# A change to a kernel

A Trainium2 kernel in raw Bass. Each change is traced through the code before it is run; then its result is given, and at the end why.

## The inputs

From the reference program:

~~~python
D_MODEL = 1024
BATCH = 1
SEQ = 2048
DEPTH = 1
CHUNK = 64
NORM_EPS = 1e-6
L2_EPS = 1e-6
CONV_WIDTH = D_MODEL // 2
CONV_K = 3
HGRN_HEADS = 4
HGRN_DK = 128
HGRN_DV = 128
HGRN_WIDTH = HGRN_HEADS * HGRN_DK
GDN_QK_HEADS = 4
GDN_V_HEADS = 8
GDN_DK = 128
GDN_DV = 128
GDN_CONV_K = 4
GDN_QK_WIDTH = GDN_QK_HEADS * GDN_DK
GDN_V_WIDTH = GDN_V_HEADS * GDN_DV
N_BRANCHES = 3
IN_SPLITS = (CONV_WIDTH, CONV_WIDTH, CONV_WIDTH, CONV_WIDTH,
             HGRN_WIDTH, HGRN_WIDTH, HGRN_HEADS * HGRN_DV, HGRN_HEADS * HGRN_DV,
             GDN_QK_WIDTH, GDN_QK_WIDTH, GDN_V_WIDTH, GDN_V_HEADS, GDN_V_HEADS, GDN_V_WIDTH,
             N_BRANCHES * D_MODEL)
IN_COLS = sum(IN_SPLITS)
MIN_F = 1e-30
kernel_name = "hybrid_conv_hgrn2_gdn_gated_merge"
_drawn_inputs = setup_inputs
def setup_inputs(seed: int = 0) -> dict:
    key = jax.random.key(seed)
    ks = jax.random.split(key, 16)
    f32 = jnp.float32
    nrm = lambda k, shape, scale: jax.random.normal(k, shape, f32) * scale
    dt = jnp.exp(jax.random.uniform(ks[7], (DEPTH, GDN_V_HEADS), f32, np.log(1e-3), np.log(1e-1)))
    return {
        "x": nrm(ks[0], (BATCH, SEQ, D_MODEL), 1.0),
        "norm_w": 1.0 + nrm(ks[1], (DEPTH, D_MODEL), 0.02),
        "w_in": nrm(ks[2], (DEPTH, D_MODEL, IN_COLS), D_MODEL ** -0.5),
        "b_gate": nrm(ks[3], (DEPTH, N_BRANCHES * D_MODEL), 0.1),
        "conv_a": nrm(ks[4], (DEPTH, CONV_K, CONV_WIDTH), CONV_K ** -0.5),
        "conv_c": nrm(ks[5], (DEPTH, GDN_CONV_K, 2 * GDN_QK_WIDTH + GDN_V_WIDTH), GDN_CONV_K ** -0.5),
        "a_log": jnp.log(jax.random.uniform(ks[6], (DEPTH, GDN_V_HEADS), f32, 1.0, 16.0)),
        "dt_bias": dt + jnp.log(-jnp.expm1(-dt)),
        "lower_bounds": nrm(ks[8], (DEPTH, HGRN_WIDTH), 0.5),
        "hgrn_norm_w": 1.0 + nrm(ks[9], (DEPTH, HGRN_DV), 0.02),
        "gdn_norm_w": 1.0 + nrm(ks[10], (DEPTH, GDN_DV), 0.02),
        "w_out_a": nrm(ks[11], (DEPTH, CONV_WIDTH, D_MODEL), CONV_WIDTH ** -0.5),
        "w_out_b": nrm(ks[12], (DEPTH, HGRN_HEADS * HGRN_DV, D_MODEL), (HGRN_HEADS * HGRN_DV) ** -0.5),
        "w_out_c": nrm(ks[13], (DEPTH, GDN_V_WIDTH, D_MODEL), GDN_V_WIDTH ** -0.5),
        "w_o": nrm(ks[14], (DEPTH, D_MODEL, D_MODEL), D_MODEL ** -0.5),
        "final_norm_w": 1.0 + nrm(ks[15], (D_MODEL,), 0.02),
    }
def setup_inputs(seed=0):
    import zlib
    import numpy as np
    out = dict(_drawn_inputs(seed))
    spreads = {}
    factors = {'norm_w': 3.089,
     'b_gate': 3.016,
     'hgrn_norm_w': 8.0,
     'gdn_norm_w': 8.0,
     'final_norm_w': 2.861}
    for name, (base, spread) in spreads.items():
        noise = np.random.default_rng([zlib.crc32(name.encode()), seed]).standard_normal(out[name].shape)
        drawn = base * np.exp(spread * noise) if base else spread * noise
        out[name] = __import__('jax').numpy.asarray(drawn.astype(out[name].dtype))
    for name, factor in factors.items():
        out[name] = (out[name] * factor).astype(out[name].dtype)
    return out
~~~

## The kernel

This version passes the check below. Parts that the changes do not touch are left out, as marked.

~~~python
from contextlib import ExitStack
import concourse.bass as bass
from concourse import mybir
F32 = mybir.dt.float32
F32R = mybir.dt.float32r
I32 = mybir.dt.int32
ALU = mybir.AluOpType
ACT = mybir.ActivationFunctionType
P = 128
LEVELS = P.bit_length() - 1
BLK = 512
EPS = 1e-6
# ... lines 13 to 16 left out
SILU_TABLES = "silu_and_others"
# ... lines 18 to 168 left out
def norm_and_transpose(nc, dm, io, keep, h_dram, front):
# ... lines 170 to 177 left out
    with ExitStack() as c:
        sb = lambda n, s, d=F32: c.enter_context(nc.sbuf_tensor(n, s, d))
# ... lines 180 to 202 left out
        raw_of = {P1: B11, P2: B21, P3: B22, P5: B11, P7: B12, P6: B22, P4: B21}
        highs = (P1, P2, P3, P5, P7, P6, P4)
        dve_lows = (P1, P2, P3, P5, P7, P6, P4)
        sums = {P5: 1, P7: 2, P6: 3, P4: 4}
# ... lines 207 to 211 left out
        with nc.Block() as block:
            @block.sync
            def _(sp):
# ... lines 215 to 218 left out
                def store(t):
                    sp.wait_ge(weighed, 2 * t + 2)
                    sp.dma_start(hd[:, :, t * P:(t + 1) * P], ht[:, t % HT, :, :]).then_inc(h_out[t % HT], 16)
# ... lines 222 to 225 left out
                for t in range(2, T):
                    load(t)
                    if t - XIN - 1 >= first:
                        store(t - XIN - 1)
# ... lines 230 to 232 left out
                for t in range(T - XIN - 1, T):
                    store(t)
# ... lines 235 to 244 left out
            def _(act):
# ... lines 246 to 261 left out
                def high(j):
                    if j in sums:
                        act.wait_ge(b_sum, sums[j])
                    else:
                        act.wait_ge(weighed, 2 * (per if j in (P1, P2) else first))
# ... lines 267 to 272 left out
                nc.scalar.preload_act_table_set(TABLES)
                after = {4: [lambda: high(P1)], 5: [lambda: high(P2)], 6: [lambda: keep_small(0)], 8: [lambda: high(P3)],
                         10: [lambda: high(P5), lambda: keep_small(1)], 11: [lambda: high(P7)], 12: [lambda: high(P6)],
                         13: [lambda: high(P4)], 14: [lambda: keep_small(2)]}
# ... lines 277 to 327 left out
            def _(dve):
# ... lines 329 to 344 left out
                def block_sum(j):
                    if j == P5:
                        dve.wait_ge(weighed, 2 * first)
                        dve.wait_ge(summed, first)
                        dve.wait_ge(b_low, dve_lows.index(P1) + 1)
                    elif j == P7:
                        dve.wait_ge(b_sum, sums[P5])
                    elif j == P6:
                        dve.wait_ge(b_low, dve_lows.index(P3) + 1)
                        dve.wait_ge(b_sum, sums[P7])
                    else:
                        dve.wait_ge(b_low, dve_lows.index(P2) + 1)
                        dve.wait_ge(b_sum, sums[P6])
                    of = lambda b: hraw[:, b, :, :]
                    to, a, b = {P5: (B11, B12, B11), P7: (B12, B22, B12), P6: (B22, B22, B11), P4: (B21, B21, B22)}[j]
# ... lines 360 to 369 left out
                after = {5: [lambda: low(P1)], 6: [lambda: low(P2)], 7: [lambda: table(0)], 8: [lambda: block_sum(P5)],
                         9: [lambda: block_sum(P7), lambda: low(P3)], 10: [lambda: block_sum(P6)], 11: [lambda: block_sum(P4), lambda: low(P5)],
                         12: [lambda: table(1), lambda: low(P7)], 13: [lambda: low(P6)], 14: [lambda: low(P4)], 15: [lambda: table(2)]}
# ... lines 373 to 395 left out
P1, P2, P3, P4, P5, P6, P7 = range(7)
# ... lines 397 to 402 left out
def project(nc, dm, io, keep, front, h_dram, s_dram, y_dram, g_dram):
# ... lines 404 to 406 left out
    SB, HK = dm.seq // (2 * BLK), K // 2
    pairs = []
    for sb in range(SB):
        for g in range(groups):
            v = 2 * g
            pairs += [(sb, g, "conv", (dm.c_q + g * P, dm.c_k + g * P), (tiles["q"] + g, tiles["k"] + g), (g, dm.qh + g)),
# ... lines 413 to 419 left out
        for n in range(0, 3 * K, 2):
            pairs.append((sb, n, "gate", (dm.gates + n * P, dm.gates + (n + 1) * P), (n, n + 1), None))
    N = len(pairs)
    assert N % SB == 0
    last_of = [sb * (N // SB) + N // SB - 1 for sb in range(SB)]
    kind = [x[2] for x in pairs]
    def before(p):
        return p - 1 if p > 0 and p - 1 not in last_of else None
    product_no, form_no = {}, {}
    for p in range(N):
        q = before(p)
        for of, j in ((p, P1), (q, P4), (p, P2), (q, P3), (p, P6), (p, P5), (p, P7)):
            if of is not None:
                product_no[of, j] = len(product_no) + 1
        if p in last_of:
            for j in (P4, P3):
                product_no[p, j] = len(product_no) + 1
    for p in range(-1, N):
        for of, j in ((p + 1, P1), (p, P4), (p + 1, P2), (p, P3), (p + 1, P6), (p + 1, P5), (p + 1, P7)):
# ... lines 439 to 462 left out
    with ExitStack() as c:
# ... lines 464 to 467 left out
        wh, wl = (lambda j: front["w0_high"][:] if j == P1 else wh_rest[:, w_at[j], :, :]), (
            lambda j: front["w0_low"][:] if j == P1 else wl_rest[:, w_at[j], :, :])
        w_at = {j: n for n, j in enumerate((P2, P3, P4, P5, P6, P7))}
# ... lines 471 to 489 left out
        w_in, b_in = [sem(f"w_in{i}") for i in range(2)], {n: sem("b_in_" + n) for n in ("b11", "b12", "b22", "b21", "b21_again", "b22_again")}
        high, low, prod = sem("high"), sem("low"), sem("prod")
        s_made = sem("s_made")
        m1_ready, u2_ready, u3_ready = sem("m1_ready"), sem("u2_ready"), sem("u3_ready")
        c11, c22, c12 = sem("c11"), sem("c22"), sem("c12")
        x_act, x_dve = sem("x_act"), sem("x_dve")
        b_high, b_low_pool, b_low_dve, b_sum = sem("b_high"), sem("b_low_pool"), sem("b_low_dve"), sem("b_sum")
        by_act, by_dve, conved, posted = sem("by_act"), sem("by_dve"), sem("conved"), sem("posted")
        exped, ranged, logged, z_silu = sem("exped"), sem("ranged"), sem("logged"), sem("z_silu")
        out_done = front["out_done"]
        keys_in, k1_in, hin_in, zin_in = sem("keys_in"), sem("k1_in"), sem("hin_in"), sem("zin_in")
        nil_made, nil_out, sq_made, sq_sum, rn_made, qk_made, la_made, gb_sum, dec_made, dm_made, kq_made, ak_made, aq_made = (
            sem(n) for n in ("nil_made", "nil_out", "sq_made", "sq_sum", "rn_made", "qk_made", "la_made", "gb_sum", "dec_made", "dm_made",
                             "kq_made", "ak_made", "aq_made"))
        ak_out, x_in, x_set, x_banked, x_step, xi_made, xi_out = (sem(n) for n in ("ak_out", "x_in", "x_set", "x_banked", "x_step", "xi_made", "xi_out"))
        x_steps = 2 * (SUB - 2)
        zeroed, step, masks_set, masks_cut = sem("zeroed"), sem("step"), sem("masks_set"), sem("masks_cut")
        tail_v, tail_a = sem("tail_v"), sem("tail_a")
        half = lambda p, u, k: raw[p % 2][:, u, HK * k:HK * k + HK, :]
        place = lambda p, j: {P1: half(p, 0, 0), P2: half(p, 0, 1), P4: half(p, 1, 1), P5: s1[:], P6: half(p, 0, 0),
                              P7: half(p, 1, 0), P3: half(p, 0, 1)}[j]
        of_unit = lambda p, u, t: craw[:, p % 2, u, 3 + t * BLK:3 + (t + 1) * BLK]
        wide = lambda t: t.rearrange("p (a b) n -> p a (b n)", b=2)
        lows_of = lambda j: bl[:, j, :, :].bitcast(F32)
        b_place = {"b11": work[:], "b12": lows_of(P2), "b22": lows_of(P6), "b21": lows_of(P5), "b21_again": lows_of(P4),
                   "b22_again": lows_of(P3)}
        b_free = {"b12": P2, "b22": P6, "b21": P5, "b21_again": P4, "b22_again": P3}
        b_block = {"b11": (0, 0), "b12": (0, 1), "b22": (1, 1), "b21": (1, 0), "b21_again": (1, 0), "b22_again": (1, 1)}
# ... lines 518 to 524 stand in the diff
        def halves(j):
            return (j[0], slice(HK // 2 * j[1], HK // 2 * (j[1] + 1))) if isinstance(j, tuple) else (j, slice(0, HK))
        def split_parts(j):
            of, k = halves(j)
            if of == P7:
                return t3[:], bh[:, of, k, :], bl[:, of, k, :]
            return form_place[of], wide(bh[:, of, :, :]), wide(bl[:, of, :, :])
        def slot(x):
            return ring[:, ring_no[x] % RING, :]
        def wait_slot(engine, x):
            n = ring_no[x] // RING
            if n > 0:
                engine.wait_ge(out_done[ring_no[x] % RING], 16 * n)
        def wait_c_free(engine, p, u, t):
            if p < 2:
                return
            if kind[p - 2] in ("silu", "gate"):
                if (u, t) != (1, 0):
                    engine.wait_ge(by_act, act_no[p - 2, u, t])
            else:
                engine.wait_ge(posted, posted_of.index(p - 2) + 1)
        begin = N // SB * (SB - 1) + 7 * groups
        assert kind[begin] == "gate" and kind[begin - 1] == "gated" and N - begin == 12
        def x_free(engine, p):
            if p in x_by_act:
                engine.wait_ge(x_act, x_by_act.index(p) + 1)
            else:
                engine.wait_ge(x_dve, x_by_dve.index(p) + 1)
        with nc.Block() as block:
            @block.sync
            def _(sp):
                def load_weights(p):
                    if p >= 2:
                        sp.wait_ge(low, form_no[p - 2, P3])
                    for u in range(2):
                        col = pairs[p][3][u]
                        sp.dma_start(raw[p % 2][:, u, :, :], io["w_in"][0, :, col:col + P].rearrange("(k p) c -> p k c", p=P)
                                     ).then_inc(w_in[p % 2], 16)
                def load_block(sb, n):
                    if n in b_free:
                        sp.wait_ge(prod, product_no[last_of[sb - 1], b_free[n]])
                    else:
                        sp.wait_ge(posted, len([p for p in posted_of if p <= last_of[sb - 1]]))
# ... lines 568 to 570 left out
                def store(x):
                    p, part, t = x
                    sb, g, _, _, to, _ = pairs[p]
                    if made_by_act(x):
                        sp.wait_ge(by_act, act_no[x])
                    else:
                        sp.wait_ge(by_dve, dve_no[x])
                    cut = slice((2 * sb + t) * BLK, (2 * sb + t + 1) * BLK)
                    if kind[p] == "gated":
                        dst = y_dram[g, :, cut]
                    elif kind[p] == "gate":
                        dst = g_dram[to[part], :, cut]
                    elif kind[p] == "forget":
                        dst = s_dram[{"v": to[1], "k": tiles["hk"] + g, "n": tiles["h_neg_g"] + g}[part], :, cut]
                    else:
                        dst = s_dram[to[part], :, cut]
                    sp.dma_start(dst, slot(x)).then_inc(out_done[ring_no[x] % RING], 16)
                def first_keys():
                    sp.wait_ge(posted, posted_of.index(begin - 1) + 1)
                    for r in range(RING):
                        sp.wait_ge(out_done[r], 16 * len([n for n in range(len(results)) if n % RING == r and results[n][0] <= last_of[0]]))
# ... lines 592 to 597 left out
                def first_blocks_out():
                    sp.wait_ge(ak_made, 2)
                    sp.dma_start(whole_blocks(begun["ak_dram"], V), begun["ak"]).then_inc(ak_out, 16)
                def first_blocks_in():
                    sp.wait_ge(ak_out, 16)
                    sp.wait_ge(prod, product_no[N - 1, P1])
                    sp.dma_start(begun["X"][:], diagonal_blocks(begun["ak_dram"], V)).then_inc(x_in, 16)
                def first_branch_tiles():
                    sp.wait_ge(prod, product_no[N - 1, P2])
                    sp.dma_start(begun["hin"][:, 0, :, :], s_dram[0:5 * dm.hh, :, 0:P].rearrange("t p n -> p t n")).then_inc(hin_in, 16)
                def second_keys():
                    sp.wait_ge(low, form_no[N - 1, P3])
                    sp.dma_start(begun["kin"], s_dram[tiles["q"]:tiles["q"] + 2 * dm.qh, :, P:2 * P].rearrange("t p n -> p t n")).then_inc(k1_in, 16)
                def first_values():
                    at = tiles["q"] + 2 * dm.qh
                    sp.wait_ge(prod, product_no[N - 1, P6])
                    sp.dma_start(begun["zin"][:, 0, :, :], s_dram[at:at + 2 * dm.vh, :, 0:P].rearrange("t p n -> p t n")).then_inc(zin_in, 16)
                def first_inverses_out():
                    sp.wait_ge(nil_out, 32)
                    for k, name in enumerate(("XI", "XT")):
                        sp.wait_ge(xi_made, k + 1)
                        sp.dma_start(diagonal_blocks(begun["inv_dram"][k], V), begun[name][:]).then_inc(xi_out, 16)
                load_weights(1)
                for p in range(N):
                    q = before(p)
                    own = [x for x in results if x[0] == q]
                    first = 2 if q is not None and kind[q] == "forget" else 0
# ... lines 625 to 635 stand in the diff
                            store(x)
                        load_block(sb, "b21_again")
                        store(late[2])
                        load_block(sb, "b22_again")
                        store(late[3])
                        continue
                    for x in own[:first]:
                        store(x)
                    if p + 2 < N:
                        load_weights(p + 2)
                    if p == N - 1:
                        first_blocks_out()
                        for x in own[:2]:
                            store(x)
                        first_blocks_in()
                        first_branch_tiles()
                        store(own[2])
                        second_keys()
                        store(own[3])
                        first_values()
                        first_inverses_out()
                        for x in results:
                            if x[0] == p:
                                store(x)
                        continue
                    for x in own[first:]:
                        store(x)
# ... lines 663 to 672 left out
            def _(pool):
# ... lines 674 to 680 left out
                def token_low(sb, j):
                    exact, high_, low_ = split_parts(j)
                    pool.wait_ge(b_high, len(b_order) * (sb - 1) + b_order.index(j) + 1)
                    nc.gpsimd.tensor_tensor(low_, exact, high_.bitcast(F32), ALU.subtract).then_inc(b_low_pool, 1)
                pool.sem_inc(low, 1)
                for j in (P2, P6, P5, P7):
                    low_part(0, j)
                for p in range(N):
                    for of, j in ((p + 1, P1), (p, P4), (p + 1, P2), (p, P3), (p + 1, P6), (p + 1, P5), (p + 1, P7)):
                        if of < N:
                            low_part(of, j)
                        if p - 1 in last_of and (of, j) == (p + 1, P5):
                            token_low(pairs[p][0], P3)
# ... lines 694 to 697 left out
                pool.wait_ge(low, form_no[N - 1, P3])
                fill_masks(pool, front["masks"], masks_set, masks_cut)
            @block.tensor
            def _(pe):
                def product(p, j, to, opens):
                    pe.wait_ge(low, form_no[p, j])
                    if p - 1 in last_of:
                        sb = pairs[p][0]
                        if sb > 0 and j in pool_lows:
                            pe.wait_ge(b_low_pool, len(pool_lows) * (sb - 1) + pool_lows.index(j) + 1)
                        elif sb > 0:
                            pe.wait_ge(b_low_dve, len(dve_lows) * (sb - 1) + dve_lows.index((P7, 1) if j == P7 else j) + 1)
# ... lines 710 to 714 left out
                def c21(p):
                    pe.wait_ge(u3_ready, p + 1)
                    product(p, P4, X[p % 2], False)
                def c12_last(p):
                    pe.wait_ge(c22, p + 1)
                    product(p, P3, Z[p % 2], False)
# ... lines 721 to 739 left out
                for p in range(N):
# ... lines 741 to 745 left out
                    product(p, P1, X[p % 2], True)
                    if q is not None:
# ... lines 748 to 750 left out
                    product(p, P2, Y[p % 2], True)
                    if q is not None:
                        c12_last(q)
                    pe.wait_ge(m1_ready, p + 1)
                    product(p, P6, X[p % 2], False)
                    if p >= 2:
                        pe.wait_ge(c12, p - 1)
                    product(p, P5, Z[p % 2], True)
                    pe.wait_ge(u2_ready, p + 1)
                    product(p, P7, X[p % 2], False)
                    if p in last_of:
# ... lines 762 to 764 left out
            def _(act):
                fn = nc.scalar.activation
                def high_part(p, j):
                    if p > 0:
                        act.wait_ge(prod, product_no[p - 1, j])
                    if j in (P1, P2, P4):
                        act.wait_ge(w_in[p % 2], 32 * (p // 2) + 32 * (p % 2))
                    else:
                        act.wait_ge(s_made, 4 * p + {P5: 1, P7: 2, P6: 3, P3: 4}[j])
                    fn(wh(j), place(p, j), ACT.Copy).then_inc(high, 1)
                def token_high(sb, j):
                    of, _ = halves(j)
                    exact, high_, _ = split_parts(j)
                    act.wait_ge(prod, product_no[last_of[sb - 1], of])
                    if of in of_block:
                        act.wait_ge(b_in[of_block[of]], 16 * sb)
                    else:
                        act.wait_ge(b_sum, len(sum_order) * (sb - 1) + sum_order.index(j) + 1)
                    fn(high_, exact, ACT.Copy).then_inc(b_high, 1)
                def squash(x, src):
# ... lines 785 to 787 left out
                    else:
                        at = rows["b_gate"] + pairs[x[0]][1] + x[1]
# ... lines 790 to 793 left out
                def from_x(q):
                    act.wait_ge(prod, product_no[q, P4])
# ... lines 796 to 821 left out
                def finish_early(q):
                    if kind[q] == "gate" and kind[q - 1] != "gate":
                        nc.scalar.preload_act_table_set(SIGMOID_TABLES)
# ... lines 825 to 828 left out
                    elif kind[q] == "forget":
                        nc.scalar.preload_act_table_set(TABLES)
# ... lines 831 to 839 left out
                def finish_late(q):
                    if kind[q] == "conv":
                        silu_conv((q, 1, 1))
                    elif kind[q] in ("silu", "gate"):
                        act.wait_ge(c12, q + 1)
                        squash((q, 0, 1), of_unit(q, 0, 1))
                    elif kind[q] == "forget":
                        exp_of(q, 1)
                    elif kind[q] == "gated":
                        silu_z(q, 1)
                def finish_last(q):
                    if kind[q] == "conv":
                        silu_conv((q, 0, 1))
                    elif kind[q] == "forget":
                        logs_of(q, 1)
                        nc.scalar.preload_act_table_set(SILU_TABLES)
# ... lines 856 to 859 left out
                def first_norms():
                    nc.scalar.preload_act_table_set(TABLES)
# ... lines 862 to 867 left out
                    nc.scalar.preload_act_table_set(SIGMOID_TABLES)
                def first_decays_between():
                    nc.scalar.preload_act_table_set(TABLES)
# ... lines 871 to 874 left out
                    nc.scalar.preload_act_table_set(SIGMOID_TABLES)
# ... lines 876 to 886 left out
                for j in (P2, P6, P5, P7):
# ... lines 888 to 892 left out
                act.wait_ge(tail_a, 2)
                fn(z[:, 5, :], z[:, 4, :], ACT.Ln, bias=1.0).then_inc(tail_a, 1)
                nc.scalar.preload_act_table_set(SILU_TABLES)
                for p in range(N):
                    q, more = before(p), p + 1 < N
                    act.wait_ge(prod, product_no[p, P1])
                    if p > 0:
                        act.wait_ge(c11, p)
                    fn(m1[:], X[p % 2][:], ACT.Copy).then_inc(m1_ready, 1)
                    if more:
                        high_part(p + 1, P1)
                    if p in last_of and more:
                        token_high(pairs[p][0] + 1, P1)
                    if q is not None:
                        finish_early(q)
                        if q in x_by_act:
                            from_x(q)
                    high_part(p, P4)
                    if more:
                        high_part(p + 1, P2)
                    high_part(p, P3)
                    after_switch = p - 2 in last_of
                    if q is not None and not after_switch:
                        finish_mid(q)
                    if p in opening:
                        opening[p]()
                    act.wait_ge(prod, product_no[p, P6])
                    if p >= 2:
                        act.wait_ge(c12, p - 1)
                    fn(u2[:, p % 2, :], X[p % 2][:], ACT.Copy).then_inc(u2_ready, 1)
                    if more:
                        high_part(p + 1, P6)
                    if after_switch:
# ... lines 926 to 933 stand in the diff
                    act.wait_ge(prod, product_no[p, P7])
# ... lines 935 to 963 stand in the diff
                chain = [0]
                def link(ins):
                    chain[0] += 1
                    ins.then_inc(step, 1)
                    dve.wait_ge(step, chain[0])
                def token_sum(sb, j):
                    at, of_low = len(sum_order) * (sb - 1), lambda l: len(dve_lows) * (sb - 1) + dve_lows.index(l) + 1
                    of, k = halves(j)
                    if of == P5:
                        dve.wait_ge(b_in["b12"], 16 * sb)
                        dve.wait_ge(b_low_dve, of_low(P1))
                        x = tt(work[:], b_place["b12"], work[:], ALU.subtract)
                    elif of == P7:
                        if k.start == 0:
                            dve.wait_ge(b_in["b22"], 16 * sb)
                        else:
                            dve.wait_ge(b_low_dve, of_low((P7, 0)))
                        x = tt(t3[:], b_place["b22"][:, k, :], b_place["b12"][:, k, :], ALU.subtract)
                    elif of == P6:
                        dve.wait_ge(b_sum, at + sum_order.index(P5) + 1)
                        p = last_of[sb - 1] - 1
                        for x in results:
                            if x[0] == p:
                                dve.wait_ge(by_act, act_no[x])
                        x = tt(t2, wide(b_place["b22"]), wide(work[:]), ALU.subtract)
                    else:
                        dve.wait_ge(b_sum, at + sum_order.index(P6) + 1)
                        dve.wait_ge(b_in["b21_again"], 16 * sb)
                        for r in range(RING):
                            upto = [n for n in range(len(results)) if n % RING == r and results[n][0] <= last_of[sb - 1]]
                            dve.wait_ge(out_done[r], 16 * len(upto))
                        x = tt(wide(ring[:]), wide(b_place["b21_again"]), t2, ALU.subtract)
                    x.then_inc(b_sum, 1)
                def token_low(sb, j):
                    exact, high_, low_ = split_parts(j)
                    dve.wait_ge(b_high, len(b_order) * (sb - 1) + b_order.index(j) + 1)
                    if j in (P2, P6):
                        dve.wait_ge(b_sum, len(sum_order) * (sb - 1) + sum_order.index((P7, 1)) + 1)
                    elif j == P5:
                        dve.wait_ge(b_low_dve, len(dve_lows) * (sb - 1) + dve_lows.index(P2) + 1)
                    tt(low_, exact, high_.bitcast(F32), ALU.subtract).then_inc(b_low_dve, 1)
                def early_sums(p):
                    dve.wait_ge(w_in[p % 2], 32 * (p // 2) + 32 * (p % 2))
                    if p > 0:
                        dve.wait_ge(low, form_no[p - 1, P5])
# ... lines 1009 to 1012 left out
                def second_sum(p):
                    dve.wait_ge(low, form_no[p, P1])
                    tt(half(p, 0, 0), s1[:], half(p, 0, 0), ALU.subtract).then_inc(s_made, 1)
                def fourth_sum(p):
                    dve.wait_ge(low, form_no[p, P2])
                    dve.wait_ge(s_made, 4 * p + 3)
                    tt(half(p, 0, 1), half(p, 0, 1), half(p, 0, 0), ALU.subtract).then_inc(s_made, 1)
                def take_c11(p):
                    dve.wait_ge(prod, product_no[p, P2])
# ... lines 1022 to 1024 left out
                def take_c22(p):
                    dve.wait_ge(prod, product_no[p, P5])
# ... lines 1027 to 1035 left out
                def take_c12(p):
                    dve.wait_ge(prod, product_no[p, P3])
# ... lines 1038 to 1050 left out
                def tail(q, u, t, at):
                    if pairs[q][0] > 0 and t == 0:
                        link(nc.vector.tensor_copy(craw[:, q % 2, u, 0:3], tails[:, at, :]))
                    if pairs[q][0] == 0 and t == 1:
                        link(nc.vector.tensor_copy(tails[:, at, :], craw[:, q % 2, u, 2 * BLK:2 * BLK + 3]))
                def conv(q, u, t):
                    x, at = (q, u, t), pairs[q][5][u]
# ... lines 1058 to 1070 left out
                def forget_range(q, t):
                    e, g = of_unit(q, 0, t), pairs[q][1]
# ... lines 1073 to 1090 left out
                def taps_of(q, t):
                    if t == 0:
                        dve.wait_ge(prod, product_no[q, P4])
# ... lines 1094 to 1101 left out
                    g = pairs[q][1]
# ... lines 1103 to 1106 left out
                def gate_of(q, t):
# ... lines 1108 to 1111 left out
                    if t == 0:
                        dve.wait_ge(prod, product_no[q, P4])
# ... lines 1114 to 1131 left out
                def finish_late(q):
                    if kind[q] == "conv":
                        conv(q, 1, 1)
                        conv(q, 0, 1)
                    elif kind[q] == "forget":
                        forget_scan(q, 0)
                        forget_range(q, 1)
                    elif kind[q] == "taps":
                        taps_of(q, 1)
                    elif kind[q] == "gated":
                        gate_of(q, 1)
# ... lines 1143 to 1176 left out
                def first_an():
                    dve.wait_ge(low, form_no[N - 2, P3])
# ... lines 1179 to 1182 left out
                            dve.wait_ge(kq_made, g + 1)
                            tt(two(begun[name], g), free_ap(E[g][:, part, :], 0, [[2 * P, 2], [0, 2], [1, P]]), two(dec0, g), ALU.mult).then_inc(made, 1)
                def first_unit_diagonal():
                    dve.wait_ge(x_in, 16)
                    nc.vector.memset(free_ap(begun["X"][:], 0, [[SUB + 1, SUB]]), 1.0).then_inc(x_set, 1)
                def first_substitution():
                    dve.wait_ge(x_banked, 1)
                    for j in range(SUB - 2, 0, -1):
                        at, n = 2 * (SUB - 2 - j), SUB - 1 - j
                        if at > 0:
                            dve.wait_ge(x_step, at)
                        above, part = free_ap(inverse, j + 1, [[SUB, j], [1, n]]), begun["part"]
                        tt(part[:, 0:j, 0:n], free_ap(begun["X"][:], j, [[SUB, j], [0, n]]), free_ap(inverse, j * SUB + j + 1, [[0, j], [1, n]]),
                           ALU.mult).then_inc(x_step, 1)
                        dve.wait_ge(x_step, at + 1)
                        tt(above, above, part[:, 0:j, 0:n], ALU.add).then_inc(x_step, 1)
                opening = {begin + 1: first_constants, begin + 5: first_keys, begin + 7: first_weighted_decays, N - 1: first_unit_diagonal}
                dve.wait_ge(zeroed, 3)
                early_sums(0)
                decays_begun()
                second_sum(0)
                fourth_sum(0)
                for p in range(N):
                    if p == 1:
                        decays_ended()
                    q, more = before(p), p + 1 < N
                    if q is not None and before(q) is not None:
# ... lines 1210 to 1215 stand in the diff
                        second_sum(p + 1)
                    if not more:
                        first_an()
                    take_c11(p)
                    if p in opening:
                        opening[p]()
                    half_ends, sb = p in last_of and more, pairs[p][0] + 1
                    if half_ends:
                        token_low(sb, P1)
# ... lines 1225 to 1240 stand in the diff
                            finish_last(q)
                        finish_early(p)
                        finish_mid(p)
                        if half_ends:
                            token_sum(sb, (P7, 0))
# ... lines 1246 to 1260 stand in the diff
    tiles, H, Q, V = branch_tiles(dm), dm.hh, dm.qh, dm.vh
    assert H == 4 and Q == 4 and V == 8
    NH, NK, NZ = 5 * H, 2 * Q, 2 * V
    KH, QH, NG, VH, ZH = (tiles[k] for k in ("hk", "hq", "h_neg_g", "hv", "hz"))
    HOP = H * P
    last = P - 1
    win = dm.win
    NB = P // SUB
    hw, begun = keep["head_w"], front["begun"]
    ak_dram, inv_dram = begun["ak_dram"], begun["inv_dram"]
    with ExitStack() as c:
        sb = lambda n, s, d=F32: c.enter_context(nc.sbuf_tensor(n, s, d))
        masks = {**keep["masks"], **front["masks"]}
        hin, zin, kin = begun["hin"], begun["zin"], begun["kin"]
        la_t, db, rn = sb("la_t", [P, 2, V, P], F32R), sb("db", [P, V, P]), sb("rn", [P, 2, Q * P])
        W = sb("W", [P, V, P])
        inputs = sb("inputs", [P, 2, NH + NZ, P])
        col, neg_b = sb("col", [P, 3, win, V]), sb("neg_b", [P, win, V])
        la_parts = sb("la_parts", [P, 2, win, V], F32R)
        ones_r, later_r = sb("ones_r", [P, P], F32R), sb("later_r", [P, P], F32R)
        dec, eg, qkn, pairs = begun["dec"], begun["spare"], begun["qk"], begun["pairs"]
        sq = sb("sq", [P, 2, Q * P])
        ak_odd, aq_odd = sb("ak_odd", [P, V, P]), sb("aq_odd", [P, V, P])
        ak, aq = (lambda v: ak_odd[:] if v % 2 else begun["ak"]), (lambda v: aq_odd[:] if v % 2 else begun["aq"])
        X, XI, XT, part = (begun[n] for n in ("X", "XI", "XT", "part"))
        R, TT = sb("R", [P, V, P]), sb("T", [P, V, P])
        vt, kt = sb("vt", [P, V, P]), sb("kt", [P, Q, P])
# ... lines 1288 to 1328 left out
        with nc.Block() as block:
            @block.sync
            def _(sp):
# ... lines 1332 to 1343 left out
                def store(w):
                    u = w % 2
                    wait(sp, w, "y_h", 1)
                    sp.dma_start(y_dram[dm.wa:dm.wa + H, :, cut(w)].rearrange("t p n -> p t n"), yh[:, u, :, :]).then_inc(yh_out[u], 16)
                    wait(sp, w, "y_c", 2)
                    sp.dma_start(y_dram[dm.wa + H:dm.wa + H + V, :, cut(w)].rearrange("t p n -> p t n"), yc[:, u, :, :]).then_inc(yc_out[u], 16)
# ... lines 1350 to 1381 left out
                for w in range(win):
# ... lines 1383 to 1386 left out
                    if w > 0:
                        store(w - 1)
# ... lines 1389 to 1394 left out
                store(win - 1)
            @block.gpsimd
            def _(pool):
# ... lines 1398 to 1454 left out
                tt(pairs, keep["ident"][:], masks["upper"][:, 0, :], ALU.add).then_inc(pairs_set, 1)
# ... lines 1456 to 1739 left out
            def _(act):
                nc.scalar.preload_act_table_set(TABLES)
# ... lines 1742 to 1762 left out
                def level_exp(w, l):
                    wait(act, w, "dx_ready", l + 1)
                    more = w + 1 < win
# ... lines 1766 to 1770 left out
                    elif l == 2:
                        wait(act, w + 1, "eg_ready", 2) if more else wait(act, w, "kt_ready", 1)
                    elif l == 3:
                        wait(act, w + 1, "aq_ready", 2) if more else wait(act, w, "res", 8)
                    elif l == 4:
                        wait(act, w + 1, "eg_ready", 1) if more else wait(act, w, "hv_ready", 1)
# ... lines 1777 to 1892 left out
            def _(dve):
# ... lines 1894 to 1952 left out
                def pair_scores(w):
                    wait(dve, w - 1, "m_ho", 1)
                    wait(dve, w, "m_hs", 1)
                    tt(A[:], HB[0][:], free_ap(pairs, 0, [[0, H], [1, P]]), ALU.mult).then_inc(sems["h_pred"], 1)
# ... lines 1957 to 2057 left out
                for w in range(win):
                    v = w + 1
                    more = v < win
# ... lines 2061 to 2067 left out
                    if w > 0:
                        level_32(w)
                        if more:
# ... lines 2071 to 2073 left out
                        if more:
# ... lines 2075 to 2083 left out
                    if more:
                        unit_diagonal(v)
                    level_kq(w, 4)
                    if more:
# ... lines 2088 to 2092 left out
                    if more:
# ... lines 2094 to 2096 left out
                    if more:
                        substitute(v, (8, 7, 6, 5))
                    level_pred(w, 6)
                    if more:
                        substitute(v, (4, 3, 2, 1))
                    weigh_c(w)
                    if more:
# ... lines 2104 to 2106 left out
                    if more:
# ... lines 2108 to 2110 left out
def merge(nc, dm, io, keep, front, lead, y_dram, g_dram, out):
# ... lines 2112 to 2115 left out
    with ExitStack() as c:
        sb = lambda n, s, d=F32: c.enter_context(nc.sbuf_tensor("m_" + n, s, d))
# ... lines 2118 to 2145 left out
        with nc.Block() as block:
            @block.sync
            def _(sp):
# ... lines 2149 to 2168 left out
                def load_x(r):
                    if r >= 2:
                        sp.wait_ge(x_out[r % 2], 16 * (r // 2))
                    else:
                        sp.wait_ge(o_low, D)
                    sp.dma_start(xr[:, r % 2, :], io["x"][0, r * P:(r + 1) * P, :]).then_inc(x_in[r % 2], 16)
                def store(r):
                    sp.wait_ge(out_ready, r + 1)
                    sp.dma_start(out[0, r * P:(r + 1) * P, :], xr[:, r % 2, :]).then_inc(x_out[r % 2], 16)
                load_w(2)
                for u in range(2):
                    sp.wait_ge(yc_out[u], 16 * (R // 2))
                for k in range(2, 4):
                    load_y(0, k)
                load_w(3)
                for u in range(2):
                    sp.wait_ge(yh_out[u], 16 * (T * R // 2))
                    sp.wait_ge(yc_out[u], 16 * (T * R // 2))
                for b in range(3):
                    load_g(0, b)
                for n in range(D * T):
                    tb, d = n // D, n % D
                    opens = d == 0 and tb > 0
                    for i in range(2 if opens else 0, 4):
                        if 4 * (n + 1) + i < UNITS:
                            load_w(4 * (n + 1) + i)
                        if n > 0 and i == 0:
                            load_g(n, 1)
                        if n > 0 and i == 2 and not opens:
                            load_g(n, 2)
                    if n + 1 < D * T:
                        load_g(n + 1, 0)
                    if tb == 0:
                        for k in of_o[d]:
                            load_o(k)
                    if tb == 0 and d == 5:
# ... lines 2205 to 2210 stand in the diff
                            load_g(n + 1, 1)
# ... lines 2212 to 2220 stand in the diff
                            if r + 2 < T * R:
                                load_x(r + 2)
                for s in range(2):
                    sp.wait_ge(x_out[s], 16 * (T * R // 2))
            @block.gpsimd
            def _(pool):
                tt = nc.gpsimd.tensor_tensor
                def y_lows(tb, k):
                    for j in range(2):
                        pool.wait_ge(y_high, 8 * tb + 2 * k + j + 1)
                        cut = slice(4 * k + 2 * j, 4 * k + 2 * j + 2)
                        tt(yl(cut.start, cut.stop), raw(yl(cut.start, cut.stop)), raw(yh[:, cut, :]), ALU.subtract).then_inc(y_low, 1)
                def w_lows(u):
                    pool.wait_ge(w_high, u + 1)
                    tt(wl[:, u % SLOTS, :, :], wraw(u), raw(wh[:, u % SLOTS, :, :]), ALU.subtract).then_inc(w_low, 1)
                def block_start(tb):
                    for k in range(4):
                        if k < SLOTS:
                            w_lows(4 * D * tb + k)
                        y_lows(tb, k)
                for k in range(SLOTS):
                    w_lows(k)
                for tb in range(T):
                    for i in range(SLOTS, 4):
                        w_lows(4 * D * tb + i)
                    for d in range(D):
                        if d < D - 1:
# ... lines 2248 to 2252 left out
            def _(pe):
                def unit(tb, d, i):
# ... lines 2255 to 2271 left out
                    for a, (w, y) in enumerate(passes):
                        if w is wl:
# ... lines 2274 to 2414 left out
def hybrid_trunk(nc, io, out):
# ... lines 2416 to 2420 left out
    with ExitStack() as c:
        sb = lambda n, s, d=F32: c.enter_context(nc.sbuf_tensor(n, s, d))
# ... lines 2423 to 2435 left out
        with ExitStack() as f:
# ... lines 2437 to 2439 left out
            begun = {"qk": work[:, 0:2, :], "spare": heads(work[:, 2:4, :]), "dec": heads(t3[:]), "later": fresh[:, 0:P], "pairs": fresh[:, P:2 * P],
                     "ak": raw0[:, 0, :, :], "aq": raw0[:, 1, :, :], "kin": raw1[:, 1, :, :],
                     "zin": at("zin", [P, 2, 2 * dm.vh, P], base + P6 * form),
                     "hin": at("hin", [P, 2, 5 * dm.hh, P], base + (7 + P1) * form),
                     **{n: at(n, [dm.vh * P // SUB, SUB, SUB], base + P1 * form + 4 * SUB * SUB * i) for i, n in enumerate(("X", "XI", "XT", "part"))},
# ... lines 2445 to 2477 left out
~~~

## The check

Each version is built for the chip and then run in the instruction-level simulator with its race detector on. The run must end, and the outputs must be finite and agree with the reference within bounds. A version can fail by a data race, a semaphore race, a deadlock, NaN or inf, wrong values, a read of memory that it has not written, or a refusal by the build. The simulator fills memory that was never written with NaN and refuses most reads of bytes that still belong to an earlier tile. The race detector takes semaphore waits and drains, with what follows from them, as order. Queue order serves between TensorE's matmuls and transposes, except in the row-tile case below; on another engine it does not order a compute instruction's write after an earlier compute instruction's read, whatever the distance. It also counts as data races, when nothing orders them, two engines on one PSUM bank and 32-partition quadrant, reads included; two matmuls from different row tiles of one tiling mode into one bank and quadrant; and two Pool instructions in which different Q7 cores both read or both write the same 16 partitions, the cores being counted from each operand's start partition. A wait on an engine's compute instruction covers its earlier compute instructions. Most reads of SBUF or PSUM bytes last written under another tensor's name are refused, padding included.

## Change 1, to the kernel above

~~~diff
--- before.py
+++ after.py
@@ -518,7 +518,7 @@
         t2 = craw[:, 0, :, 3:3 + 2 * BLK]
         form_place = {P1: wide(work[:]), P5: wide(work[:]), P2: wide(lows_of(P5)), P6: t2, P4: wide(ring[:]), P3: wide(lows_of(P3))}
         of_block = {P1: "b11", P2: "b21", P3: "b22_again"}
-        b_order = (P1, P5, (P7, 0), P6, P2, (P7, 1), P4, P3)
+        b_order = (P1, P5, (P7, 0), P2, P6, (P7, 1), P4, P3)
         sum_order = (P5, (P7, 0), P6, (P7, 1), P4)
         pool_lows, dve_lows = (P3,), (P1, (P7, 0), P2, P6, P5, (P7, 1), P4)
         assert all((p - 1) % 2 == 0 and kind[p] == kind[p - 1] == "gate" for p in last_of)
@@ -625,11 +625,12 @@
                     if p in last_of and p + 1 < N:
                         sb, late = pairs[p][0] + 1, [x for x in results if x[0] == p]
                         load_block(sb, "b11")
-                        for x in own[:-1]:
+                        for x in own[:2]:
                             store(x)
                         load_block(sb, "b12")
+                        store(own[2])
                         load_block(sb, "b22")
-                        store(own[-1])
+                        store(own[3])
                         load_block(sb, "b21")
                         load_weights(p + 2)
                         for x in late[:2]:
@@ -926,8 +927,7 @@
                         finish_mid(q)
                     if p - 1 in last_of:
                         token_high(pairs[p][0], P4)
-                        token_high(pairs[p][0], P3)
-                    if q is not None:
+                    if q is not None and not after_switch:
                         finish_late(q)
                     if more:
                         high_part(p + 1, P5)
@@ -935,29 +935,29 @@
                     if p > 0:
                         act.wait_ge(c22, p)
                     fn(u3[:], X[p % 2][:], ACT.Copy).then_inc(u3_ready, 1)
+                    if p - 1 in last_of:
+                        token_high(pairs[p][0], P3)
+                        nc.scalar.preload_act_table_set(SILU_TABLES)
+                    if after_switch:
+                        finish_late(q)
                     if not more:
                         first_inverses()
                     if p in last_of and more:
-                        token_high(pairs[p][0] + 1, P5)
+                        for j in (P5, (P7, 0), P2, P6):
+                            token_high(pairs[p][0] + 1, j)
                     if more:
                         high_part(p + 1, P7)
                     if q is not None:
                         finish_last(q)
                     if p in last_of:
+                        if more:
+                            token_high(pairs[p][0] + 1, (P7, 1))
                         finish_early(p)
-                        if more:
-                            token_high(pairs[p][0] + 1, (P7, 0))
                         if p in x_by_act:
                             from_x(p)
                         finish_mid(p)
-                        if more:
-                            token_high(pairs[p][0] + 1, P6)
-                            token_high(pairs[p][0] + 1, P2)
-                            token_high(pairs[p][0] + 1, (P7, 1))
                         finish_late(p)
                         finish_last(p)
-                        if more:
-                            nc.scalar.preload_act_table_set(SILU_TABLES)
             @block.vector
             def _(dve):
                 tt, ts, stt = nc.vector.tensor_tensor, nc.vector.tensor_scalar, nc.vector.scalar_tensor_tensor
@@ -1210,6 +1210,8 @@
                         finish_last(before(q))
                     if more:
                         early_sums(p + 1)
+                    if p - 1 in last_of:
+                        token_low(pairs[p][0], P4)
                     if q is not None:
                         finish_early(q)
                     if more:
@@ -1225,16 +1227,14 @@
                     if q is not None:
                         finish_mid(q)
                         take_c12(q)
+                    if half_ends:
+                        token_sum(sb, P5)
                     if more:
                         fourth_sum(p + 1)
                     if not more:
                         first_substitution()
-                    if half_ends:
-                        token_sum(sb, P5)
                     if q is not None:
                         finish_late(q)
-                    if p - 1 in last_of:
-                        token_low(pairs[p][0], P4)
                     take_c22(p)
                     if p in last_of:
                         if q is not None:
@@ -1246,15 +1246,15 @@
                             token_sum(sb, P6)
                             token_low(sb, (P7, 0))
                             token_sum(sb, (P7, 1))
+                            token_low(sb, P2)
+                            token_low(sb, P6)
                         take_c12(p)
                         finish_late(p)
                         finish_last(p)
                         if half_ends:
-                            token_low(sb, P2)
-                            token_low(sb, P6)
                             token_low(sb, P5)
+                            token_low(sb, (P7, 1))
                             token_sum(sb, P4)
-                            token_low(sb, (P7, 1))
         nc.clear_and_free_semaphores(own_sems)
         nc.all_engine_barrier()
 def recur(nc, dm, io, keep, front, lead, s_dram, y_dram):
@@ -2205,6 +2205,9 @@
                         fnw = io["final_norm_w"]
                         sp.dma_start(fw[:], bass.AP(fnw.tensor, 0, [[0, P], [1, dm.d]])).then_inc(fw_in, 16)
                     if d == D - 1:
+                        if tb == 0:
+                            for r in range(2):
+                                load_x(r)
                         if tb + 1 < T:
                             for k in range(4):
                                 load_y(tb + 1, k)
@@ -2212,9 +2215,6 @@
                             load_g(n + 1, 2)
                             for i in range(2):
                                 load_w(4 * (n + 2) + i)
-                        if tb == 0:
-                            for r in range(2):
-                                load_x(r)
                         for t in range(R):
                             r = tb * R + t
                             store(r)
~~~

### Trace

1. The hunks, in order.
- `b_order`: P2 moves ahead of P6, giving (P1, P5, (P7,0), P2, P6, (P7,1), P4, P3). Every `b_high` threshold follows from it.
- Sync, at the end of a half: b12 is loaded after two stores, and `own[2]` goes before b22.
- ScalarE: P3's `token_high` moves after `u3`. `finish_late(q)` on the `after_switch` trip also moves after `u3`, and the SILU preload moves there. P5, (P7,0), P2 and P6 follow `u3` of the closing pair, and (P7,1) precedes `finish_early(p)`.
- VectorE: `token_low(.., P4)` moves to just behind `early_sums(p + 1)`. `token_sum(sb, P5)` goes ahead of `fourth_sum`. P2 and P6 lows go ahead of `take_c12(p)`, and (P7,1) goes ahead of `token_sum(sb, P4)`.
- Merge: `load_x(0)` and `load_x(1)` are issued ahead of the next y, g and w loads.

2. Constants. SEQ 2048 and BLK 512 give SB = 2. The assert `N - begin == 12` with `begin = N // SB * (SB - 1) + 7 * groups` and four groups gives N/2 = 28 + 12 = 40. So N = 80, `last_of` = [39, 79], and the only changeover is at p = 39 with sb = 1. All offsets `(sb - 1)` are zero.

3. Does the ScalarE order match `b_order`? At p = 39 it issues P1, then P5, (P7,0), P2, P6, then (P7,1). At p = 40 it issues P4, then P3. `b_high` therefore runs 1 to 8 in exactly the tuple's order. No threshold is displaced.

4. Can ScalarE's new run of four at p = 39 block?
- P5 needs `b_sum` 1. VectorE makes it after `take_c12(38)`, with b12 loaded after `prod` of (39, P2) and two stores of pair 38.
- (P7,0) needs `b_sum` 2, behind `take_c22(39)`.
- P6 needs `b_sum` 3. `token_sum(P6)` waits for `by_act` of pair 38. For a gate, the last printed one is `squash((q, 0, 1), ...)` in `finish_late`, still ahead of `u3` at p = 39, because `p - 2 in last_of` is false there.
- P2 needs b21, gated by `prod` of (39, P5) and by the store of `own[3]`, both already reachable.
The VectorE bodies of `finish_early` and `finish_mid` are left out. The printed parts show no cycle.

5. VectorE after `token_sum(P6)` at p = 39: `token_low((P7,0))` needs `b_high` 3, issued before ScalarE's P6. `token_sum((P7,1))` overwrites `t3` after `b_low_dve` 2, which sits behind that wait, so ScalarE's read of `t3` is covered. `token_low(P2)` needs `b_high` 4 and `token_low(P6)` needs 5. Both also wait for `b_sum` 4, so the b12 and b22 copies in `bl` have been consumed. `token_low(P5)` overwrites b21 after `b_low_dve` 3, itself behind `b_high` 4. `take_c12(39)` waits for `prod` of (39, P3), which needs `u3_ready` 40 and `c22` 40, both given earlier. The p = 39 trip gets through.

6. `token_sum(P5)` ahead of `fourth_sum(40)`: can its wait depend on the fourth sum of 40? b12 needs only `prod` (39, P2) and two stores of pair 38. ScalarE's `high_part(39, P3)` uses `s_made` 4·39+4, made a trip earlier. There is no dependence.

7. The p = 40 trip on VectorE. `p - 1 in last_of` is true. `before(40)` is None, so the q parts vanish. The code is `early_sums(p + 1)`, then `token_low(pairs[p][0], P4)`, then `second_sum(p + 1)`. The new call waits `b_high` ≥ `b_order.index(P4) + 1` = 7. At that point `b_high` can be at most 6 unless ScalarE reaches `token_high(pairs[p][0], P4)` without help from later VectorE work. Does it?

8. The p = 40 trip on ScalarE, in order: `prod` of (40, P1); `c11` ≥ 40 (done); `m1`; `high_part(41, P1)`; `high_part(40, P4)`; `high_part(41, P2)`; `high_part(40, P3)` with `s_made` ≥ 164; `prod` of (40, P6); `c12` ≥ 39 (done); `u2`; then `if more: high_part(p + 1, P6)`. Only after that does `if p - 1 in last_of: token_high(pairs[p][0], P4)` stand. `high_part(41, P6)` has p > 0 and j = P6, so it executes `act.wait_ge(s_made, 4 * p + {P5: 1, P7: 2, P6: 3, P3: 4}[j])` = 4·41 + 3 = 167.

9. Who brings `s_made` to 167? Pairs 0 to 40 give 41·4 = 164 by the end of VectorE's p = 39 trip. The middle of `early_sums` is left out. Could it give three increments? P6's source is `place(p, P6)` = `half(p, 0, 0)`, and `second_sum` writes exactly `half(p, 0, 0)` with one `s_made` increment. `fourth_sum` then waits for `4 * p + 3` and adds the fourth. That makes four per pair, with `second_sum` the third. `early_sums(41)` thus reaches 166, and 167 is `second_sum(41)`.

10. The cycle closes. VectorE stands at `token_low(.., P4)` waiting for `b_high` 7, with `second_sum(41)` behind it in its stream. ScalarE stands at `high_part(41, P6)` waiting for `s_made` 167, with the seventh `b_high` increment behind it. Could another engine raise either? `b_high` is incremented only in `token_high` on ScalarE, and the printed `s_made` increments are VectorE's sums. In the old code `token_low(.., P4)` stood behind `second_sum` and `fourth_sum`, so ScalarE's wait had already been fed.

11. Does anything stop the run before p = 40? `token_low((P7,1))` reads `t3` behind `b_high` 6 at p = 39, issued before ScalarE's `finish_early(39)`. `token_sum(P4)` reads `t2` and b21_again, and its `b_in` follows `prod` of (39, P4). No new overlap shows. The moved SILU preload lies beyond the stall. The merge's `load_x` waits on `o_low` D, and its producer is left out. That block also lies after the stall.

12. Weighing: the wait pair of steps 7 to 10 is independent of timing, and any schedule reaches it at p = 40. No earlier race was found in the printed lines. The forecast is a deadlock between ScalarE and VectorE just after the first half of the tokens, with TensorE, Pool and the sync queue stalling behind them.

Verdict before the run: it deadlocks (chance of passing: 3 in 100).

### Result

The version deadlocked.

~~~text
DeadlockException: Deadlock detected!
simulate(): machine quiescent with 20 timeline(s) still parked — deadlock:
  core 0 I-1196: parked on SemWait { wait: SyncWait { sync_type: semaphore, id: 142, ant_name: Some("p_low"), wait_mode: sem_ge_imm, wait_value: Some(296), wait_reg: None }, receive_overhead_ns: 0 }
  core 0 I-12342: parked on SemWait { wait: SyncWait { sync_type: semaphore, id: 144, ant_name: Some("p_s_made"), wait_mode: sem_ge_imm, wait_value: Some(167), wait_reg: None }, receive_overhead_ns: 8 }
  core 0 I-15563: parked on SemWait { wait: SyncWait { sync_type: semaphore, id: 153, ant_name: Some("p_b_high"), wait_mode: sem_ge_imm, wait_value: Some(7), wait_reg: None }, receive_overhead_ns: 7 }
  core 0 I-2212: parked on SemWait { wait: SyncWait { sync_type: semaphore, id: 141, ant_name: Some("p_high"), wait_mode: sem_ge_imm, wait_value: Some(290), wait_reg: None }, receive_overhead_ns: 35 }
[cut]
~~~

## Trying a fix

Steps 8 to 10 found it. In the message, `p_s_made` at 167 is ScalarE's `high_part(41, P6)`, and `p_b_high` at 7 is VectorE's `token_low(.., P4)`. `second_sum(41)` must precede that low; placing the low directly behind it keeps it ahead of `take_c11`.

~~~diff
--- before.py
+++ after.py
@@ -1211,10 +1211,10 @@
                     if more:
                         early_sums(p + 1)
-                    if p - 1 in last_of:
-                        token_low(pairs[p][0], P4)
                     if q is not None:
                         finish_early(q)
                     if more:
                         second_sum(p + 1)
+                    if p - 1 in last_of:
+                        token_low(pairs[p][0], P4)
                     if not more:
                         first_an()
~~~

`second_sum(41)` brings `s_made` to 167, so ScalarE passes `high_part(41, P6)` and its P4 high brings `b_high` to 7. That path needs products P1 and P6 of pair 40, but not `take_c11(40)`, so no new cycle shows. No count changes. The remaining risk lies beyond the old stall: the delayed `finish_late`, reuse of `ring` and `craw`, and the merge's earlier `load_x` wait, whose producer is left out. Passing is likely. Chance of passing: 77 in 100.

The patched version passed the check.

The run confirms that the cycle was the fault; the patched version was not run on a chip. The patch cures it. The low is still ahead of `take_c11(40)` and `fourth_sum(41)`, but gives up its place before `second_sum(41)`. The cause's "`second_sum(41)` must precede that low" is too strong: issuing `token_high(pairs[p][0], P4)` before `high_part(p + 1, P6)` on ScalarE would also break the cycle. No hunk was tested alone.

## Why change 1 failed

The deciding rule is that an engine works through its stream in order, so a wait holds back every increment behind it. The Trainium skill's PSUM page calls the ScalarE and VectorE queues strict FIFO. In the original kernel the same ScalarE order was safe because `token_low(.., P4)` stood behind `second_sum`; its place behind `fourth_sum` was not needed for this wait, as the patched version shows. A chip would hang too, since the waits are in the program (not run).

The trace in hindsight. The forecast before the first run was right, and steps 7 to 10 decided it. Step 6 is false in "b12 needs only `prod` (39, P2) and two stores of pair 38": `load_block(sb, "b11")`, with its wait on `posted`, also stands ahead on the sync queue. That wait does not touch `fourth_sum(40)`, so the conclusion stands. Step 9 inferred the two increments of `early_sums`, whose middle is left out, from the printed `place(p, P6)`, `second_sum` and the wait for `4 * p + 3` in `fourth_sum`; the printed map P5: 1, P7: 2, P6: 3, P3: 4 agrees. Steps 4 and 11 rested partly on left-out bodies; the run reaching the predicted waits settles that trip 39 did not block either engine. The moved merge loads lie after the stall, and the patched version, which passed, keeps them.

To carry over. When a wait is moved earlier in one engine's stream, list the increments now behind it, and check that the engine expected to satisfy the wait needs none of them, directly or through another engine, before its own increment.
